# A change to a kernel

A Trainium2 kernel in raw Bass. Each change is traced through the code before it is run; then its result is given, and at the end why.

## The inputs

From the reference program:

~~~python
D_MODEL = 1024
BATCH = 1
SEQ = 512
DEPTH = 2
N_MIXERS = 2
N_POOL_LAYERS = (DEPTH + 1) // 2
N_ATTN_LAYERS = DEPTH // 2
POOL_WINDOWS = (2, 4, 8, 16)
N_POOL_GROUPS = len(POOL_WINDOWS)
POOL_GC = D_MODEL // N_POOL_GROUPS
HEAD_DIM = 64
N_HEADS = D_MODEL // HEAD_DIM
N_KV_HEADS = 4
N_GROUPS = N_HEADS // N_KV_HEADS
WINDOW = 128
BLOCK = 128
QKV_DIM = (N_HEADS + 2 * N_KV_HEADS) * HEAD_DIM
D_FF = 2816
CONV_W = 3
RMS_EPS = 1e-6
DEPTH_2 = 1
N_MIXERS_2 = 4
D_FF_2 = 4 * D_MODEL
CONV_KERNEL = 31
SHORT_CONV = 3
FOX_HEADS = 16
FOX_HEAD_DIM = D_MODEL // FOX_HEADS
Q_BLOCK = 128
GLA_HEADS = 4
GLA_DK = D_MODEL // 2
GLA_DV = D_MODEL
GLA_DK_HEAD = GLA_DK // GLA_HEADS
GLA_DV_HEAD = GLA_DV // GLA_HEADS
GLA_GATE_RANK = 16
GLA_TAU = 16.0
GLA_CHUNK = 64
_drawn_inputs = setup_inputs
def setup_inputs(seed=0):
    out = dict(first_inputs(seed))
    for name, value in second_inputs(seed + 1).items():
        if name != "x":
            out[name + "_2"] = value
    return out
def setup_inputs(seed=0):
    import zlib
    import numpy as np
    out = dict(_drawn_inputs(seed))
    spreads = {}
    factors = {'attn_b_qkv': 3.691,
     'attn_sinks': 3.156,
     'ffn_conv_b': 3.04,
     'a_b_in_2': 4.511,
     'a_ln_b_2': 5.132,
     'a_b_out_2': 3.093}
    for name, (base, spread) in spreads.items():
        noise = np.random.default_rng([zlib.crc32(name.encode()), seed]).standard_normal(out[name].shape)
        drawn = base * np.exp(spread * noise) if base else spread * noise
        out[name] = jnp.asarray(drawn.astype(out[name].dtype))
    for name, factor in factors.items():
        out[name] = (out[name] * factor).astype(out[name].dtype)
    return out
~~~

## The kernel

This version passes the check below. Parts that the changes do not touch are left out, as marked.

~~~python
from contextlib import ExitStack
import numpy as np
import concourse.bass as bass
from concourse import mybir
F32 = mybir.dt.float32
F32R = mybir.dt.float32r
ALU = mybir.AluOpType
ACT = mybir.ActivationFunctionType
AX_X = mybir.AxisListType.X
P = 128
D = 1024
T = 512
C = D // P
NBLK = T // P
EPS = 1e-6
WINDOWS = (2, 4, 8, 16)
PAD = max(WINDOWS)
HEADS, KV, HD = 16, 4, 64
REP = HEADS // KV
FF_PAIRS = 2816 // P
FF_PARTS = (8, 8, 6)
MLP_PARTS = (8, 8, 8, 8)
TAPS = 31
PE_TAPS = (9, 8, 7, 7, 7, 7, 12, 13)
POOL_TAPS = (11, 11, 11, 11, 11, 11, 10, 5)
LATE_TAPS = (4, 5, 6, 6, 6, 6, 1, 0)
PARTS = 6
SLOTS = 4
AHEAD = 3
KT = 8
MASKED = -1.0e30
VEC_PARTS = [("pool_b", C), ("pool_scale", C), ("g_mix0", C), ("g_mix1", C), ("g_ffn0", C), ("g_ffn1", C),
             ("g_final", C), ("g_mix2", C), ("g_mlp2", C), ("b_qkv", 12), ("b_in", 2 * C), ("conv_b", C),
             ("ln_g", C), ("ln_b", C), ("b_out", C), ("sinks", HEADS), ("glu", 2 * FF_PAIRS * 8),
             ("conv_w", C * TAPS)]
VEC = {}
_at = 0
for _name, _n in VEC_PARTS:
    VEC[_name] = _at
    _at += _n
VEC_COLS = _at
CST_DIST, CST_INV, CST_ID = 0, 2 * P, 2 * P + PAD
CST_COLS = CST_ID + P
class Phase:
    def __init__(self, name, weights, units, tiles, unit, chain):
        self.name, self.weights, self.units, self.tiles = name, weights, units, tiles
        self.unit, self.chain = unit, chain
        self.end_chain = chain + (2 * units if name == "pool" else units)
def plan(w):
    phases, unit, chain = {}, 0, 0
    def add(name, weights, units, tiles):
        nonlocal unit, chain
        phases[name] = ph = Phase(name, weights, units, tiles, unit, chain)
        unit, chain = unit + units, ph.end_chain
    def add_mlp(kind, parts, per_part):
        order = [("up", 0)]
        for q in range(1, len(parts)):
            order += [("up", q), ("down", q - 1)]
        order.append(("down", len(parts) - 1))
        for what, q in order:
            if what == "up":
                add(f"{kind}_up{q}", w[f"{kind}_up{q}"], per_part * parts[q], C)
            else:
                add(f"{kind}_down{q}", w[f"{kind}_down{q}"], C, parts[q])
    add("pool", w["pool"], 4, 4)
    add_mlp("ffn0", FF_PARTS, 2)
    add("qkv", w["qkv"], 12, C)
    add("wo", w["wo"], C, C)
    add_mlp("ffn1", FF_PARTS, 2)
    add("ain", w["ain"], 2 * C, C)
    add("aout", w["aout"], C, C)
    add_mlp("mlp", MLP_PARTS, 1)
    return phases, unit, chain
def row(t, c):
    if isinstance(c, int):
        return t[:, c, :]
    return t[:, bass.ds(c, 1), :].rearrange("p o n -> p (o n)")
def col(t, e):
    return t[:, e:e + 1] if isinstance(e, int) else t[:, bass.ds(e, 1)]
def run(eng, step, n, peel_first=False, peel_last=False):
    lo, hi = int(peel_first), n - int(peel_last)
    if peel_first:
        step(0)
    if hi - lo == 1:
        step(lo)
    elif hi > lo:
        with eng.Fori(lo, hi) as i:
            step(i)
    if peel_last:
        step(n - 1)
def build(nc, xT, vec_in, cst_in, w_in, out):
    ph, UNITS, CHAINS = plan(w_in)
    order = list(ph.values())
    with ExitStack() as ctx:
        def sb(name, shape, dt=F32, scope=ctx):
            return scope.enter_context(nc.sbuf_tensor(name, shape, dt))
        def sem(name):
            return ctx.enter_context(nc.semaphore(name))
        res = sb("res", [P, C, T])
        with ExitStack() as own:
            bias = sb("bias", [P, HEADS, 2 * P], F32, own)
        xh = sb("xh", [P, C, T], F32R)
        xl = sb("xl", [P, C, T], F32R)
        raw = sb("raw", [P, SLOTS, KT * P])
        whi = sb("whi", [P, SLOTS, KT * P], F32R)
        wlo = sb("wlo", [P, SLOTS, KT * P], F32R)
        vec = sb("vec", [P, VEC_COLS])
        cst = sb("cst", [P, CST_COLS])
        ones = sb("ones", [P, P])
        eps = sb("eps", [P, 5])
        gfm = sb("gfm", [P, C])
        pbs = sb("pbs", [P, C])
        r1 = sb("r1", [P, T])
        rms = sb("rms", [P, T])
        rinv = sb("rinv", [P, T])
        ssum = sb("ssum", [P, 2, T])
        sq = sb("sq", [P, 2, T])
        u = sb("u", [P, 4, 2 + T])
        tmp = sb("tmp", [P, 4, T])
        gate = sb("gate", [P, 2, T])
        prod = sb("prod", [P, 2, T])
        with ExitStack() as own:
            ahi = sb("ahi", [P, 2, 8, T], F32R, own)
            alo = sb("alo", [P, 2, 8, T], F32R, own)
        with ExitStack() as own:
            zp = sb("zp", [P, 12, 2, PAD + T], F32, own)
        with ExitStack() as own:
            ohi = sb("ohi", [P, C, T], F32R, own)
        with ExitStack() as own:
            qkvT = sb("qkvT", [P, 12, T], F32, own)
            olo = sb("olo", [P, C, T], F32R, own)
            vt = sb("vt", [P, NBLK, 2, P], F32, own)
            prob = sb("prob", [P, 3, REP, 2 * P], F32, own)
            pT = sb("pT", [P, 2, 2, REP * P], F32, own)
            oq = sb("oq", [P, 2, REP * HD], F32, own)
            stat = sb("stat", [P, 6, NBLK * KV, REP], F32, own)
        with ExitStack() as own:
            ylo = sb("ylo", [P, C, T], F32R, own)
            yhi = sb("yhi", [P, C, T], F32R, own)
        with ExitStack() as own:
            hv = sb("hv", [P, C, T], F32, own)
            hc = sb("hc", [P, 2, TAPS - 1 + T], F32, own)
            hch = sb("hch", [P, 2, TAPS - 1 + T], F32R, own)
            hcl = sb("hcl", [P, 2, TAPS - 1 + T], F32R, own)
            dgh = sb("dgh", [P, 2, max(PE_TAPS) * P], F32R, own)
            dgl = sb("dgl", [P, 2, max(PE_TAPS) * P], F32R, own)
            cwh = sb("cwh", [P, C * TAPS], F32R, own)
            cwl = sb("cwl", [P, C * TAPS], F32, own)
            tapped = sb("tapped", [P, PARTS, T], F32, own)
        bank = [ctx.enter_context(nc.psum_tensor(f"bank{b}", [P, T], F32)) for b in range(8)]
        acc = bank[0:4]
        norm = bank[4:6]
        taps = bank[5]
        x_in = [sem(f"x_in{q}") for q in range(4)]
        head_loaded = sem("head_loaded")
        vec_loaded = sem("vec_loaded")
        cst_loaded = sem("cst_loaded")
        w_loaded = [sem(f"w_loaded{s}") for s in range(SLOTS)]
        hi_done = sem("hi_done")
        lo_done = sem("lo_done")
        chain_done = sem("chain_done")
        acc_free = sem("acc_free")
        setup = sem("setup")
        xh_ready = sem("xh_ready")
        xl_ready = sem("xl_ready")
        sq_ready = sem("sq_ready")
        sq_odd = sem("sq_odd")
        ssum_ready = sem("ssum_ready")
        norm_done = sem("norm_done")
        rms_ready = sem("rms_ready")
        rinv_ready = sem("rinv_ready")
        slide = sem("slide")
        pool_slide = sem("pool_slide")
        res_biased = sem("res_biased")
        pooled = sem("pooled")
        tap2_done = sem("tap2_done")
        tap1_done = sem("tap1_done")
        tap0_done = sem("tap0_done")
        gate_ready = sem("gate_ready")
        prod_ready = sem("prod_ready")
        act_hi = sem("act_hi")
        act_lo = sem("act_lo")
        qkv_ready = sem("qkv_ready")
        vT_done = sem("vT_done")
        v_ready = sem("v_ready")
        scores_done = sem("scores_done")
        bias_ready = sem("bias_ready")
        biased = sem("biased")
        max_steps = sem("max_steps")
        exp_done = sem("exp_done")
        den_steps = sem("den_steps")
        pT_done = sem("pT_done")
        pT_ready = sem("pT_ready")
        pv_done = sem("pv_done")
        o_scaled = sem("o_scaled")
# ... lines 196 to 221 left out
        stored = sem("stored")
        ident = cst[:, CST_ID:CST_ID + P]
        def v(name, e=0):
            return col(vec, VEC[name] + e)
        def bias_of(h):
            return gate[:, h // 2, (h % 2) * 2 * P:(h % 2 + 1) * 2 * P] if h < REP else bias[:, h, :]
        def square_of(c):
            return sq[:, c] if c < 2 else tmp[:, c - 2] if c < 6 else gate[:, c - 6]
        tok = slice(PAD, PAD + T)
        def doublings(g):
            pair = 4 + 2 * g
            steps, src, shift, dst = [], g, 1, pair
            while shift < WINDOWS[g]:
                steps.append((src, dst, shift))
                src, shift, dst = dst, 2 * shift, 2 * pair + 1 - dst
            return steps
        NORMS = ["pool", "ffn0", "qkv", "ffn1", "ain", "mlp"]
        GAIN = {"pool": "g_mix0", "ffn0": "g_ffn0", "qkv": "g_mix1", "ffn1": "g_ffn1", "mlp": "g_mlp2"}
        X = {name: C * k for k, name in enumerate(NORMS)}
        SS = {"qkv": 1, "ffn1": 10, "ain": 19, "mlp": 19 + 17}
        SQ = {"ffn0": 4, "qkv": 12, "ffn1": 20, "ain": 28, "mlp": 44}
        ND = {"qkv": 0, "ffn1": 1, "ain": 2, "mlp": 4}
        RR = {"pool": 0, "ffn0": 1, "qkv": 2, "ffn1": 3, "ain": 4, "mlp": 7}
# ... lines 245 to 254 left out
        def used(unit):
            return 2 * unit + 2 if isinstance(unit, int) and unit < 4 else unit + 5
        def loads(base, i, k):
            return 16 * (i + (base + k) // SLOTS + 1)
        block = ctx.enter_context(nc.Block())
        @block.sync
        def _(sp):
            def load(p, i, k):
# ... lines 263 to 273 left out
                if free is not None:
                    sp.wait_ge(lo_done, free)
                sp.dma_start(raw[:, k, 0:p.tiles * P], src).then_inc(w_loaded[k], 16)
            for p in order:
                run(sp, lambda i: [load(p, i, k) for k in range(SLOTS)], p.units // SLOTS)
            last = ph["mlp_down3"]
            for c in range(C):
                sp.wait_ge(acc_free, last.chain + c + 1)
                sp.dma_start(out[:, c, :], res[:, c, :]).then_inc(stored, 16)
            sp.wait_ge(stored, 16 * C)
        @block.gpsimd
        def _(pool):
            for c in range(0, C, 2):
                pool.wait_ge(x_in[c // 2], 16)
                if c >= 2:
                    pool.wait_ge(sqsum_done, c - 1)
                nc.gpsimd.tensor_tensor(sq[:, 0, :], res[:, c, :], res[:, c, :], ALU.mult)\
                    .then_inc(sq_ready, 1)
            pool.wait_ge(setup, 1)
# ... lines 293 to 302 left out
            def add_squares(name):
                per = 2 if name == "ain" else 1
                for n in range(per * C):
                    which, buf = (n % 2, n % 2) if name == "ain" else (0, n % 2)
                    pool.wait_ge(sq_ready, SQ[name] + n + 1)
                    pool.wait_ge(ssum_ready, SS[name] + n + 1)
                    nc.gpsimd.tensor_tensor(ssum[:, which, :], ssum[:, which, :], sq[:, buf, :], ALU.add)\
                        .then_inc(ssum_ready, 1)
            add_squares("qkv")
            pool.wait_ge(cst_loaded, 16)
            pool.wait_ge(prod_ready, FF_PAIRS)
            for h in range(HEADS):
                if h == REP:
                    pool.wait_ge(chain_done, ph["qkv"].end_chain)
                slope = float(np.float32(2.0 ** (-8.0 / HEADS * (h + 1))))
                nc.gpsimd.tensor_scalar(bias_of(h), cst[:, CST_DIST:CST_DIST + 2 * P], slope * HD ** 0.5,
                                        None, ALU.mult).then_inc(bias_ready, 1)
            add_squares("ffn1")
            add_squares("ain")
            made = adds = 0
            for c in range(C):
                if c >= 2:
                    pool.wait_ge(hv_ready, c - 1)
                for k in range(1, POOL_TAPS[c]):
                    a = tapped[:, made % PARTS, :] if k == 1 else prod[:, c % 2, :]
                    pool.wait_ge(tapped_ready, made + k + 1)
                    if k > 1:
                        pool.wait_ge(tapped_steps, adds)
                    nc.gpsimd.tensor_tensor(prod[:, c % 2, :], a, tapped[:, (made + k) % PARTS, :], ALU.add)\
                        .then_inc(tapped_steps, 1)
                    adds += 1
# ... lines 334 to 338 left out
        def _(pe):
            def three(out_, hi, lo, mh, ml, first, last):
                nc.tensor.matmul(out_, hi, mh, start=first, stop=False)
                nc.tensor.matmul(out_, hi, ml, start=False, stop=False)
                return nc.tensor.matmul(out_, lo, mh, start=False, stop=last)
            def chain(p, i, k, hi, lo):
                chain_no = p.chain + SLOTS * i + k
                pe.wait_ge(lo_done, p.unit + SLOTS * i + k + 1)
                pe.wait_ge(acc_free, chain_no - 3)
                for t in range(p.tiles):
                    w = slice(t * P, (t + 1) * P)
                    mm = three(acc[k][:], whi[:, k, w], wlo[:, k, w], hi[:, t, :], lo[:, t, :],
                               t == 0, t == p.tiles - 1)
                mm.then_inc(chain_done, 1)
            def first_chains(name, norm_name, n=2):
# ... lines 354 to 360 left out
                for t in range(C):
# ... lines 362 to 371 left out
                    for k in range(n):
                        mm = three(acc[k][:], whi[:, k, w], wlo[:, k, w], xh[:, t, :], xl[:, t, :],
                                   t == 0, t == C - 1)
                        if t == C - 1:
                            mm.then_inc(chain_done, 1)
            def sum_features(name, which=0):
                adds = 17 if name == "ain" else 9
                pe.wait_ge(ssum_ready, SS[name] + adds)
                if which == 0:
                    pe.wait_ge(rms_ready, RR[name])
                nc.tensor.matmul(norm[which][:], ones[:], ssum[:, which, :], start=True, stop=True)\
                    .then_inc(norm_done, 1)
            def sum_square(count, c):
                pe.wait_ge(sq_ready, count + c + 1)
                mm = nc.tensor.matmul(norm[0][:], ones[:], sq[:, c % 2, :], start=(c == 0), stop=(c == C - 1))
                mm.then_inc(sqsum_done, 1)
            def project(name, first, peel_last=False):
                p = ph[name]
                def step(i):
                    peeled = first is not None and isinstance(i, int) and i == 0
                    n = 2 if peeled else 0
                    if peeled:
                        first_chains(name, first, n)
                    for k in range(n, SLOTS):
                        chain(p, i, k, xh, xl)
                run(pe, step, p.units // SLOTS - int(peel_last), peel_first=first is not None)
            def down(name, buf, acts_before):
                p = ph[name]
                pe.wait_ge(act_lo, acts_before + p.tiles)
                run(pe, lambda i: [chain(p, i, k, ahi[:, buf], alo[:, buf]) for k in range(SLOTS)],
                    C // SLOTS)
            def feed_forward(kind, parts):
                for q in range(len(parts)):
                    project(f"{kind}_up{q}", kind if q == 0 else None)
                    if q:
                        down(f"{kind}_down{q - 1}", (q - 1) % 2, act0[f"{kind}_up{q - 1}"])
                q = len(parts) - 1
                down(f"{kind}_down{q}", q % 2, act0[f"{kind}_up{q}"])
            pe.wait_ge(setup, 1)
            for c in range(C):
                if c % 2:
                    pe.wait_ge(sq_odd, c // 2 + 1)
                else:
                    pe.wait_ge(sq_ready, c // 2 + 1)
                nc.tensor.matmul(norm[0][:], ones[:], sq[:, c % 2, :], start=(c == 0), stop=(c == C - 1))\
                    .then_inc(sqsum_done, 1)
            for g in range(4):
                pe.wait_ge(lo_done, g + 1)
                for o in range(2):
# ... lines 421 to 423 left out
                    for t in range(2):
                        pe.wait_ge(xl_ready, 2 * g + t + 1)
                        w = slice((2 * o + t) * P, (2 * o + t + 1) * P)
                        mm = three(acc[c % 4][:], whi[:, g, w], wlo[:, g, w], xh[:, 2 * g + t, :],
                                   xl[:, 2 * g + t, :], t == 0, t == 1)
                    mm.then_inc(chain_done, 1)
# ... lines 430 to 434 left out
            STEPS = [(n, g) for n in range(NBLK) for g in range(KV)]
            def keys(n):
                return P if n == 0 else 0
            def scores(s):
                n, g = STEPS[s]
                k0, half = keys(n), slice(HD * (g % 2), HD * (g % 2) + HD)
                if s >= 2:
                    pe.wait_ge(biased, REP * (s - 1))
                for i in range(REP):
                    o = (i % 2) * 2 * P
                    mm = nc.tensor.matmul(acc[2 * (s % 2) + i // 2][:, o + k0:o + 2 * P],
                                          qkvT[half, 4 * (g // 2) + i, n * P:(n + 1) * P],
                                          qkvT[half, 8 + g // 2, (n - 1) * P + k0:(n + 1) * P],
                                          start=True, stop=True)
                mm.then_inc(scores_done, 1)
            def transposes(s):
                n, _ = STEPS[s]
                pe.wait_ge(exp_done, s + 1)
                if s >= 1:
                    pe.wait_ge(pT_ready, s)
                for b in range(keys(n) // P, 2):
                    for i in range(REP):
                        mm = nc.tensor.transpose(bank[4 + b][:, i * P:(i + 1) * P],
                                                 prob[:, s % 3, i, b * P:(b + 1) * P], ident)
                mm.then_inc(pT_done, 1)
# ... lines 460 to 473 left out
            def out_transposes(s):
                pe.wait_ge(o_scaled, s + 1)
                if s == 0:
                    pe.wait_ge(v_ready, 2)
                else:
                    pe.wait_ge(o_lo, s)
                for j in range(2):
                    mm = nc.tensor.transpose(bank[7][:, j * P:(j + 1) * P], oq[:, s % 2, j * P:(j + 1) * P], ident)
                mm.then_inc(oT_done, 1)
# ... lines 483 to 495 left out
            def wo_tiles(chunks):
                for t in chunks:
                    pe.wait_ge(o_lo, last - 2 + t // 2)
                    w = slice(t * P, (t + 1) * P)
                    for k in range(2):
                        mm = three(acc[k][:], whi[:, k, w], wlo[:, k, w], ohi[:, t, :], olo[:, t, :],
                                   t == 0, t == C - 1)
                        if t == C - 1:
                            mm.then_inc(chain_done, 1)
# ... lines 505 to 525 left out
            def convolve(c):
                b = c % 2
                pe.wait_ge(hcl_ready, c + 1)
                pe.wait_ge(diag_ready, c + 1)
                if c >= 2:
                    pe.wait_ge(hv_ready, c - 1)
                for k in range(PE_TAPS[c]):
                    w = slice(k * P, (k + 1) * P)
                    mm = three(bank[6 + b][:], dgh[:, b, w], dgl[:, b, w], hch[:, b, k:k + T],
                               hcl[:, b, k:k + T], k == 0, k == PE_TAPS[c] - 1)
                mm.then_inc(conv_done, 1)
            def feature_sum(c):
                if c == 0:
                    pe.wait_ge(rms_ready, RR["ain"] + 2)
                pe.wait_ge(hv_ready, c + 1)
                mm = nc.tensor.matmul(norm[0][:], ones[:], hv[:, c, :], start=(c == 0), stop=(c == C - 1))
                if c == C - 1:
                    mm.then_inc(mean_done, 1)
# ... lines 544 to 555 left out
            for sem_, count, c in ((xcsq_ready, 1, 0), (xcsq_ready, 2, 1), (early_pair, 1, 2), (late_sums, 3, 4)):
                pe.wait_ge(sem_, count)
                mm = nc.tensor.matmul(norm[1][:], ones[:], square_of(c), start=(c == 0), stop=(c == 4))
            mm.then_inc(sqsum_done, 1)
            p = ph["aout"]
            pe.wait_ge(lo_done, p.unit + 2)
            pe.wait_ge(acc_free, p.chain - 2)
            for t in range(C):
                pe.wait_ge(ln_lo, t + 1)
                w = slice(t * P, (t + 1) * P)
                for k in range(2):
                    mm = three(acc[k][:], whi[:, k, w], wlo[:, k, w], yhi[:, t, :], ylo[:, t, :],
                               t == 0, t == C - 1)
                    if t == C - 1:
# ... lines 570 to 574 left out
        def _(act):
            def split_hi(base, i, k, tiles=KT):
                if isinstance(i, int) and base + SLOTS * i + k >= UNITS:
                    return
                s, unit = k % SLOTS, base + SLOTS * i + k
                act.wait_ge(w_loaded[s], loads(base, i, k))
                if not (isinstance(unit, int) and unit < SLOTS):
                    act.wait_ge(chain_done, used(unit - SLOTS))
                nc.scalar.activation(whi[:, s, 0:tiles * P], raw[:, s, 0:tiles * P], ACT.Copy)\
                    .then_inc(hi_done, 1)
            def prepare(name, c, buf, reads_done):
                if name == "ain":
                    gain = col(gfm, c)
                else:
                    gain = v(GAIN[name], c)
                if name in SS:
                    act.wait_ge(ssum_ready, SS[name] + (1 + 2 * c if name == "ain" else c))
                if reads_done:
                    act.wait_ge(chain_done, reads_done)
                nc.scalar.activation(row(xh, c), row(res, c), ACT.Copy, scale=gain).then_inc(xh_ready, 1)
                if name == "pool":
                    return
                if name == "ain":
                    nc.scalar.activation(sq[:, 0, :], row(res, c), ACT.Square).then_inc(sq_ready, 1)
                    nc.scalar.activation(sq[:, 1, :], row(res, c), ACT.Square, scale=v("g_final", c))\
                        .then_inc(sq_ready, 1)
                else:
                    nc.scalar.activation(sq[:, buf, :], row(res, c), ACT.Square).then_inc(sq_ready, 1)
            def root(name, which=0):
                if name == "ffn0":
                    act.wait_ge(sqsum_done, 2 * C)
                else:
                    act.wait_ge(norm_done, ND[name] + 1)
                nc.scalar.activation(rms[:], norm[which][:], ACT.Sqrt, scale=1.0 / D, bias=eps[:, 0:1])\
                    .then_inc(rms_ready, 1)
            def finish(name, norm_name, reads_done):
                p = ph[name]
                def step(i):
                    for k in range(SLOTS):
                        split_hi(p.unit, i, k + AHEAD)
                        act.wait_ge(acc_free, p.chain + SLOTS * i + k + 1)
                        prepare(norm_name, SLOTS * i + k, k % 2, reads_done)
                run(act, step, C // SLOTS)
            def plain(name, peel_last=False):
                p = ph[name]
                run(act, lambda i: [split_hi(p.unit, i, k + AHEAD) for k in range(SLOTS)], p.units // SLOTS,
                    peel_last=peel_last)
            def ffn_up(name, layer, buf, first, buffer_free):
                p = ph[name]
                pair_base, act_base, q0 = pair0[name], act0[name], pair0[name] % FF_PAIRS
                def step(i):
                    for b in range(2):
                        pair = pair_base + 2 * i + b
                        for j in range(2):
# ... lines 629 to 634 left out
                            act.wait_ge(vec_loaded, 16)
                            nc.scalar.activation(tmp[:, k, :], u[:, k, 2:2 + T], ACT.Identity,
                                                 scale=col(vec, par + 2), bias=col(vec, par + 3))\
                                .then_inc(tap2_done, 1)
                        act.wait_ge(tap0_done, 2 * pair + 2)
                        nc.scalar.activation(gate[:, b, :], tmp[:, 2 * b + 1, :], ACT.Silu)\
                            .then_inc(gate_ready, 1)
                        act.wait_ge(prod_ready, act_base + 2 * i + b + 1)
                        act.wait_ge(chain_done, buffer_free)
                        nc.scalar.activation(row(ahi[:, buf], 2 * i + b), prod[:, b, :], ACT.Copy)\
                            .then_inc(act_hi, 1)
                run(act, step, p.units // SLOTS, peel_first=bool(first))
            def mlp_up(name, buf, first, buffer_free):
                p, act_base = ph[name], act0[name]
                def step(i):
                    for k in range(SLOTS):
                        split_hi(p.unit, i, k + AHEAD)
                        if first and isinstance(i, int) and i == 0 and k == 0:
                            root(first)
                        act.wait_ge(prod_ready, act_base + SLOTS * i + k + 1)
                        act.wait_ge(chain_done, buffer_free)
                        nc.scalar.activation(row(ahi[:, buf], SLOTS * i + k), tmp[:, k, :], ACT.Copy)\
                            .then_inc(act_hi, 1)
                run(act, step, p.units // SLOTS, peel_first=bool(first))
# ... lines 659 to 673 left out
            head = VEC["glu"]
            act.dma_start(vec[:, 0:head], vec_in[:, 0:head]).then_inc(head_loaded, 16)
            for q in range(4):
                act.dma_start(res[:, 2 * q:2 * q + 2, :], xT[:, 2 * q:2 * q + 2, :]).then_inc(x_in[q], 16)
            act.dma_start(vec[:, head:], vec_in[:, head:]).then_inc(vec_loaded, 16)
            act.dma_start(cst[:], cst_in).then_inc(cst_loaded, 16)
            act.wait_ge(setup, 1)
            nc.scalar.activation(eps[:, 2:3], eps[:, 0:1], ACT.Sqrt)
            act.wait_ge(setup, 2)
            act.wait_ge(head_loaded, 16)
            for c in range(C):
                if c % 2 == 0:
                    act.wait_ge(x_in[c // 2], 16)
                if c % 2:
                    if c >= 2:
                        act.wait_ge(sqsum_done, c - 1)
                    nc.scalar.activation(sq[:, 1, :], res[:, c, :], ACT.Square).then_inc(sq_odd, 1)
                prepare("pool", c, c % 2, 0)
                if c in (1, 3, 5, 6):
                    split_hi(0, 0, (1, 3, 5, 6).index(c), 4)
            act.wait_ge(sqsum_done, C)
            nc.scalar.activation(rms[:], norm[0][:], ACT.Sqrt, scale=1.0 / D, bias=eps[:, 0:1])\
                .then_inc(rms_ready, 1)
            for c in range(C):
                act.wait_ge(xl_ready, c + 1)
                nc.scalar.activation(res[:, c, :], res[:, c, :], ACT.Identity, bias=col(pbs, c))\
                    .then_inc(res_biased, 1)
                if c in (1, 3, 5):
# ... lines 702 to 709 left out
            def qkv_step(i):
                for k in range(SLOTS):
                    split_hi(p.unit, i, k + AHEAD)
                    if isinstance(i, int) and i + k == 0:
                        root("qkv")
                    m = SLOTS * i + k
                    if isinstance(i, int) and m == p.units - 1:
                        exps(0)
                    act.wait_ge(acc_free, p.chain + m + 1)
                    act.wait_ge(vec_loaded, 16)
                    nc.scalar.activation(row(qkvT, m), tmp[:, k, :], ACT.Identity, bias=v("b_qkv", m))\
                        .then_inc(qkv_ready, 1)
            def copy_v(pr):
                act.wait_ge(vT_done, pr + 1)
                nc.scalar.activation(vt[:, :, pr, :], bank[6 + pr][:].rearrange("p (n d) -> p n d", n=NBLK),
                                     ACT.Copy).then_inc(v_ready, 1)
            def exps(s):
                k0 = P if s // KV == 0 else 0
                act.wait_ge(max_steps, 2 * (s + 1))
                for i in range(REP):
                    a = prob[:, s % 3, i, k0:2 * P]
                    nc.scalar.activation(a, a, ACT.Exp, bias=stat[:, 1, s, i:i + 1],
                                         accum_out=stat[:, 3, s, i:i + 1])
                nc.scalar.activation(stat[:, 4, s, :], stat[:, 2, s, :], ACT.Exp).then_inc(exp_done, 1)
            def copy_pT(s):
                b0 = 1 if s // KV == 0 else 0
                act.wait_ge(pT_done, s + 1)
                if s >= 2:
                    act.wait_ge(pv_done, s - 1)
                for b in range(b0, 2):
                    last = nc.scalar.activation(pT[:, s % 2, b, :], bank[4 + b][:], ACT.Copy)
                last.then_inc(pT_ready, 1)
            def out_hi(s):
                n, g = s // KV, s % KV
                act.wait_ge(oT_done, s + 1)
                nc.scalar.activation(ohi[:, 2 * g:2 * g + 2, n * P:(n + 1) * P],
                                     bank[7][:, 0:2 * P].rearrange("p (j q) -> p j q", j=2), ACT.Copy)\
                    .then_inc(o_hi, 1)
# ... lines 748 to 759 left out
            feed_forward("ffn1", FF_PARTS, 1, "ain")
            nc.scalar.activation(cwh[:], vec[:, VEC["conv_w"]:VEC["conv_w"] + C * TAPS], ACT.Copy)\
                .then_inc(taps_split, 1)
            p = ph["ain"]
            def diagonals(c):
                if c >= 2:
                    act.wait_ge(conv_done, c - 1)
                for k in range(PE_TAPS[c]):
                    e = c * TAPS + k
                    nc.scalar.activation(dgh[:, c % 2, k * P:(k + 1) * P], ident, ACT.Copy,
                                         scale=cwh[:, e:e + 1].bitcast(F32))
                    last = nc.scalar.activation(dgl[:, c % 2, k * P:(k + 1) * P], ident, ACT.Copy,
                                                scale=cwl[:, e:e + 1])
                last.then_inc(diag_ready, 1)
            def products(c, ks):
                for k in ks:
                    n = sum(POOL_TAPS[:c]) + k
                    if n >= PARTS:
                        m = n - PARTS
                        cm = next(j for j in range(C) if m < sum(POOL_TAPS[:j + 1]))
                        act.wait_ge(tapped_steps, sum(POOL_TAPS[:cm]) - cm + max(m - sum(POOL_TAPS[:cm]), 1))
                    tap = PE_TAPS[c] + k
                    nc.scalar.activation(tapped[:, n % PARTS, :], hc[:, c % 2, tap:tap + T], ACT.Identity,
                                         scale=v("conv_w", c * TAPS + tap),
                                         bias=v("conv_b", c) if k == 0 else 0.0).then_inc(tapped_ready, 1)
            nc.scalar.activation(eps[:, 3:4], eps[:, 0:1], ACT.Sqrt)
            for c in range(C):
                if c < C - 1:
                    split_hi(p.unit, 0, 2 * c + AHEAD)
                if c == 0:
                    act.wait_ge(rinv_ready, 6)
                    nc.scalar.activation(rms[:], rinv[:], ACT.Sqrt, scale=1.0 / D, bias=eps[:, 1:2])\
                        .then_inc(rms_ready, 1)
                    nc.scalar.activation(r1[:], norm[0][:], ACT.Sqrt, scale=1.0 / D, bias=eps[:, 0:1])\
                        .then_inc(rms_ready, 1)
                    act.wait_ge(taps_split, 2)
                    diagonals(0)
                act.wait_ge(acc_free, p.chain + 2 * c + 2)
                nc.scalar.activation(gate[:, c % 2, :], tmp[:, 2 * (c % 2) + 1, :], ACT.Sigmoid,
                                     bias=v("b_in", C + c)).then_inc(sig_ready, 1)
                if c < C - 1:
# ... lines 801 to 815 left out
            products(C - 1, range(PARTS, POOL_TAPS[C - 1]))
            nc.scalar.activation(eps[:, 4:5], eps[:, 0:1], ACT.Sqrt)
            for c in range(C):
                act.wait_ge(xc_ready, c + 1)
                nc.scalar.activation(square_of(c), hv[:, c, :], ACT.Square).then_inc(xcsq_ready, 1)
            act.wait_ge(sqsum_done, 2 * C + 1)
            nc.scalar.activation(rms[:], norm[1][:], ACT.Sqrt, scale=1.0 / D, bias=eps[:, 0:1]).then_inc(rms_ready, 1)
            for c in range(C):
                act.wait_ge(ln_scaled, c + 1)
# ... lines 825 to 831 left out
        def _(dve):
            V = nc.vector
            def split_lo(base, i, k, tiles=KT):
                if isinstance(i, int) and base + SLOTS * i + k >= UNITS:
                    return
                s = k % SLOTS
                dve.wait_ge(hi_done, base + SLOTS * i + k + 1)
                V.tensor_tensor(wlo[:, s, 0:tiles * P], raw[:, s, 0:tiles * P],
                                whi[:, s, 0:tiles * P].bitcast(F32), ALU.subtract).then_inc(lo_done, 1)
            def prepare(name, c):
                gain = col(gfm, c) if name == "ain" else v(GAIN[name], c)
                dve.wait_ge(xh_ready, X[name] + c + 1)
                V.scalar_tensor_tensor(row(xl, c), row(res, c), gain, row(xh, c).bitcast(F32),
                                       op0=ALU.mult, op1=ALU.subtract).then_inc(xl_ready, 1)
            def invert(name, k0):
                dve.wait_ge(rms_ready, RR[name] + 1)
                V.reciprocal(rinv[:], rms[:]).then_inc(rinv_ready, 1)
                if name in SS:
                    V.memset(ssum[:], 0.0).then_inc(ssum_ready, 1)
                dve.wait_ge(rinv_ready, k0)
            def add_residual(p, i, k):
                c = SLOTS * i + k
                dve.wait_ge(chain_done, p.chain + c + 1)
                V.tensor_tensor(row(res, c), acc[k][:], row(res, c), ALU.add).then_inc(acc_free, 1)
            def finish(name, norm_name, out_bias=None):
                p = ph[name]
# ... lines 858 to 872 left out
            def plain_down(name, peel_last=False):
                p = ph[name]
                def step(i):
                    for k in range(SLOTS):
                        split_lo(p.unit, i, k + AHEAD)
                        add_residual(p, i, k)
                run(dve, step, C // SLOTS, peel_last=peel_last)
            def ffn_up(name, layer, buf, first, rinv_count):
                p = ph[name]
                pair_base, act_base, q0 = pair0[name], act0[name], pair0[name] % FF_PAIRS
                def step(i):
                    for b in range(2):
# ... lines 885 to 889 left out
                        for j in range(2):
                            k = 2 * b + j
                            dve.wait_ge(chain_done, p.chain + SLOTS * i + k + 1)
                            V.tensor_tensor(u[:, k, 2:2 + T], acc[k][:], rinv[:], ALU.mult).then_inc(acc_free, 1)
                        for shift, done, before in ((1, tap1_done, tap2_done), (0, tap0_done, tap1_done)):
                            for j in range(2):
# ... lines 896 to 909 left out
            def mlp_up(name, buf, first, rinv_count):
                p, act_base = ph[name], act0[name]
                def step(i):
                    for k in range(SLOTS):
# ... lines 914 to 917 left out
                        dve.wait_ge(chain_done, p.chain + SLOTS * i + k + 1)
                        V.tensor_tensor(u[:, k, 2:2 + T], acc[k][:], rinv[:], ALU.mult).then_inc(acc_free, 1)
                        dve.wait_ge(acc_free, p.chain + SLOTS * i + k + 1)
                        V.scalar_tensor_tensor(tmp[:, k, :], u[:, k, 2:2 + T], 0.0, u[:, k, 2:2 + T],
# ... lines 922 to 944 left out
            V.memset(zp[:, :, :, 0:PAD], 0.0).then_inc(setup, 1)
            V.memset(ssum[:, 0, :], 0.0).then_inc(ssum_ready, 1)
            V.memset(ssum[:, 1, :], 0.0).then_inc(ssum_ready, 1)
            dve.wait_ge(head_loaded, 16)
            V.tensor_tensor(pbs[:], vec[:, VEC["pool_b"]:VEC["pool_b"] + C],
                            vec[:, VEC["pool_scale"]:VEC["pool_scale"] + C], ALU.mult)
            V.tensor_tensor(gfm[:], vec[:, VEC["g_final"]:VEC["g_final"] + C],
                            vec[:, VEC["g_mix2"]:VEC["g_mix2"] + C], ALU.mult).then_inc(setup, 1)
            for c in range(C):
                prepare("pool", c)
# ... lines 955 to 958 left out
            def stepped(ins):
                nonlocal steps
                steps += 1
                ins.then_inc(slide, 1)
                dve.wait_ge(slide, steps)
            def project_out(g):
                for c in (2 * g, 2 * g + 1):
                    dve.wait_ge(chain_done, c + 1)
                    V.tensor_tensor(zp[:, g, c % 2, tok], acc[c % 4][:], rinv[:], ALU.mult).then_inc(acc_free, 1)
            def window_sums(g):
                dve.wait_ge(acc_free, 2 * g + 2)
                for src, dst, shift in doublings(g):
                    stepped(V.tensor_tensor(zp[:, dst, :, tok], zp[:, src, :, tok],
                                            zp[:, src, :, PAD - shift:PAD - shift + T], ALU.add))
# ... lines 973 to 1004 left out
            def qkv_step(i):
                for k in range(SLOTS):
                    split_lo(p.unit, i, k + AHEAD)
                    if isinstance(i, int) and SLOTS * i + k == p.units - 1:
                        front(0)
                    if isinstance(i, int) and i + k == 0:
                        invert("qkv", 3)
                    dve.wait_ge(chain_done, p.chain + SLOTS * i + k + 1)
                    if not (isinstance(i, int) and i == 0):
                        dve.wait_ge(qkv_ready, SLOTS * i + k - 3)
                    V.tensor_tensor(tmp[:, k, :], acc[k][:], rinv[:], ALU.mult).then_inc(acc_free, 1)
            def front(s):
                k0, g = P if s // KV == 0 else 0, s % KV
# ... lines 1018 to 1045 left out
            def out_lo(s):
                n, g = s // KV, s % KV
                at = (slice(None), slice(2 * g, 2 * g + 2), slice(n * P, (n + 1) * P))
                dve.wait_ge(o_hi, s + 1)
                V.tensor_tensor(olo[at], bank[7][:, 0:2 * P].rearrange("p (j q) -> p j q", j=2),
                                ohi[at].bitcast(F32), ALU.subtract).then_inc(o_lo, 1)
# ... lines 1052 to 1068 left out
            LATE_START = 2
            def own_taps(c):
                return range(PE_TAPS[c] + POOL_TAPS[c], TAPS - LATE_TAPS[c])
            def late_taps(c):
                return range(TAPS - LATE_TAPS[c], TAPS)
            def own_tap(c, n, k):
                x, w = hc[:, c % 2, k:k + T], v("conv_w", c * TAPS + k)
                if n == 0:
                    V.tensor_scalar(taps[:], x, w, None, ALU.mult).then_inc(tap_steps, 1)
                    return
                dve.wait_ge(tap_steps, sum(len(own_taps(j)) for j in range(c)) + n)
                V.scalar_tensor_tensor(hv[:, c, :] if n == len(own_taps(c)) - 1 else taps[:], x, w, taps[:],
                                       op0=ALU.mult, op1=ALU.add).then_inc(tap_steps, 1)
            def late_tap(c, n, k):
                x, w, at = hc[:, c % 2, k:k + T], v("conv_w", c * TAPS + k), bank[6 + c % 2][:]
                if n == 0:
                    dve.wait_ge(conv_done, c + 1)
                else:
                    dve.wait_ge(late_steps, sum(LATE_TAPS[:c]) + c + n)
                V.scalar_tensor_tensor(at, x, w, at, op0=ALU.mult, op1=ALU.add).then_inc(late_steps, 1)
            def collect(c):
                dve.wait_ge(tapped_steps, sum(POOL_TAPS[:c + 1]) - c - 1)
                dve.wait_ge(tap_steps, sum(len(own_taps(j)) for j in range(c + 1)))
                V.tensor_tensor(hv[:, c, :], prod[:, c % 2, :], hv[:, c, :], ALU.add).then_inc(late_steps, 1)
                dve.wait_ge(late_steps, sum(LATE_TAPS[:c + 1]) + c + 1)
                dve.wait_ge(conv_done, c + 1)
                V.tensor_tensor(hv[:, c, :], bank[6 + c % 2][:], hv[:, c, :], ALU.add).then_inc(hv_ready, 1)
            for c in range(C):
                b = c % 2
                if c == 0:
                    split_lo(p.unit, 0, AHEAD)
                    dve.wait_ge(norm_done, ND["ain"] + 2)
                    V.tensor_scalar(rinv[:], norm[0][:], EPS, None, ALU.mult).then_inc(rinv_ready, 1)
                    dve.wait_ge(rinv_ready, 5)
                    V.tensor_tensor(rinv[:], norm[1][:], rinv[:], ALU.add).then_inc(rinv_ready, 1)
                    V.memset(ssum[:], 0.0).then_inc(ssum_ready, 1)
                    dve.wait_ge(rms_ready, RR["ain"] + 1)
                    V.reciprocal(rinv[:], rms[:]).then_inc(rinv_ready, 1)
                    dve.wait_ge(rinv_ready, 7)
                for j in range(2):
                    k = 2 * b + j
                    dve.wait_ge(chain_done, p.chain + 2 * c + j + 1)
                    V.tensor_tensor(tmp[:, k, :], acc[k][:], rinv[:], ALU.mult).then_inc(acc_free, 1)
                if 0 < c < C - 1:
                    split_lo(p.unit, 0, 2 * c + AHEAD)
# ... lines 1114 to 1116 left out
                V.scalar_tensor_tensor(hc[:, b, TAPS - 1:TAPS - 1 + T], tmp[:, 2 * b, :], v("b_in", c),
                                       gate[:, b, :], op0=ALU.add, op1=ALU.mult).then_inc(hc_ready, 1)
                dve.wait_ge(hc_ready, c + 2)
                own, late = own_taps(c), late_taps(c - 1) if c else []
# ... lines 1121 to 1145 left out
            dve.wait_ge(rms_ready, RR["mlp"])
            V.reciprocal(rinv[:], rms[:]).then_inc(rinv_ready, 1)
            dve.wait_ge(rinv_ready, 8)
            for c in range(C):
                V.tensor_tensor(hv[:, c, :], hv[:, c, :], rinv[:], ALU.mult).then_inc(ln_scaled, 1)
                if c >= 2:
                    dve.wait_ge(ln_hi, c - 1)
                    V.tensor_tensor(ylo[:, c - 2, :], hv[:, c - 2, :], yhi[:, c - 2, :].bitcast(F32),
                                    ALU.subtract).then_inc(ln_lo, 1)
            for c in (C - 2, C - 1):
                dve.wait_ge(ln_hi, c + 1)
                V.tensor_tensor(ylo[:, c, :], hv[:, c, :], yhi[:, c, :].bitcast(F32), ALU.subtract)\
                    .then_inc(ln_lo, 1)
            V.reciprocal(r1[:], r1[:]).then_inc(rinv_ready, 1)
            dve.wait_ge(rinv_ready, 9)
            finish("aout", "mlp", out_bias="b_out")
            feed_forward("mlp", MLP_PARTS, None, None, 10)
def _units(w):
    k, n = w.shape
    return np.ascontiguousarray(w.reshape(k // P, P, n // P, P).transpose(2, 1, 0, 3).reshape(n // P, P, k))
def _cols(v_):
    return v_.reshape(-1, P).T
def kernel(**inputs):
# ... lines 1169 to 1183 left out
    def by_head(t):
        return t.reshape(t.shape[:-1] + (HEADS, HD))[..., heads, :].reshape(t.shape)
# ... lines 1186 to 1208 left out
    vec = np.ascontiguousarray(np.concatenate([parts[name] for name, _ in VEC_PARTS], axis=1))
# ... lines 1210 to 1212 left out
    cst = np.ascontiguousarray(np.concatenate([near, inv, np.eye(P, dtype=np.float32)], axis=1))
# ... lines 1214 to 1216 left out
    aps = {k: nc.dram_tensor(k, t.shape, F32, kind="ExternalInput").ap() for k, t in arrays.items()}
    out = nc.dram_tensor("outT", (P, C, T), F32, kind="ExternalOutput").ap()
# ... lines 1219 to 1223 left out
~~~

## The check

Each version is built for the chip and then run in the instruction-level simulator with its race detector on. The run must end, and the outputs must be finite and agree with the reference within bounds. A version can fail by a data race, a semaphore race, a deadlock, NaN or inf, wrong values, a read of memory that it has not written, or a refusal by the build. The simulator fills memory that was never written with NaN and refuses most reads of bytes that still belong to an earlier tile. The race detector takes semaphore waits and drains, with what follows from them, as order. Queue order serves between TensorE's matmuls and transposes, except in the row-tile case below; on another engine it does not order a compute instruction's write after an earlier compute instruction's read, whatever the distance. It also counts as data races, when nothing orders them, two engines on one PSUM bank and 32-partition quadrant, reads included; two matmuls from different row tiles of one tiling mode into one bank and quadrant; and two Pool instructions in which different Q7 cores both read or both write the same 16 partitions, the cores being counted from each operand's start partition. A wait on an engine's compute instruction covers its earlier compute instructions. Most reads of SBUF or PSUM bytes last written under another tensor's name are refused, padding included.

## Change 1, to the kernel above

~~~diff
--- before.py
+++ after.py
@@ -29,6 +29,7 @@
 AHEAD = 3
 KT = 8
 MASKED = -1.0e30
+OVERLAY = 17520
 VEC_PARTS = [("pool_b", C), ("pool_scale", C), ("g_mix0", C), ("g_mix1", C), ("g_ffn0", C), ("g_ffn1", C),
              ("g_final", C), ("g_mix2", C), ("g_mlp2", C), ("b_qkv", 12), ("b_in", 2 * C), ("conv_b", C),
              ("ln_g", C), ("ln_b", C), ("b_out", C), ("sinks", HEADS), ("glu", 2 * FF_PAIRS * 8),
@@ -96,29 +97,12 @@
             return scope.enter_context(nc.sbuf_tensor(name, shape, dt))
         def sem(name):
             return ctx.enter_context(nc.semaphore(name))
-        res = sb("res", [P, C, T])
+        whi = sb("whi", [P, SLOTS, KT * P], F32R)
+        wlo = sb("wlo", [P, SLOTS, KT * P], F32R)
         with ExitStack() as own:
             bias = sb("bias", [P, HEADS, 2 * P], F32, own)
         xh = sb("xh", [P, C, T], F32R)
         xl = sb("xl", [P, C, T], F32R)
-        raw = sb("raw", [P, SLOTS, KT * P])
-        whi = sb("whi", [P, SLOTS, KT * P], F32R)
-        wlo = sb("wlo", [P, SLOTS, KT * P], F32R)
-        vec = sb("vec", [P, VEC_COLS])
-        cst = sb("cst", [P, CST_COLS])
-        ones = sb("ones", [P, P])
-        eps = sb("eps", [P, 5])
-        gfm = sb("gfm", [P, C])
-        pbs = sb("pbs", [P, C])
-        r1 = sb("r1", [P, T])
-        rms = sb("rms", [P, T])
-        rinv = sb("rinv", [P, T])
-        ssum = sb("ssum", [P, 2, T])
-        sq = sb("sq", [P, 2, T])
-        u = sb("u", [P, 4, 2 + T])
-        tmp = sb("tmp", [P, 4, T])
-        gate = sb("gate", [P, 2, T])
-        prod = sb("prod", [P, 2, T])
         with ExitStack() as own:
             ahi = sb("ahi", [P, 2, 8, T], F32R, own)
             alo = sb("alo", [P, 2, 8, T], F32R, own)
@@ -147,6 +131,24 @@
             cwh = sb("cwh", [P, C * TAPS], F32R, own)
             cwl = sb("cwl", [P, C * TAPS], F32, own)
             tapped = sb("tapped", [P, PARTS, T], F32, own)
+        sb("overlay", [P, OVERLAY])
+        res = sb("res", [P, C, T])
+        raw = sb("raw", [P, SLOTS, KT * P])
+        vec = sb("vec", [P, VEC_COLS])
+        cst = sb("cst", [P, CST_COLS])
+        ones = sb("ones", [P, P])
+        eps = sb("eps", [P, 5])
+        gfm = sb("gfm", [P, C])
+        pbs = sb("pbs", [P, C])
+        r1 = sb("r1", [P, T])
+        rms = sb("rms", [P, T])
+        rinv = sb("rinv", [P, T])
+        ssum = sb("ssum", [P, 2, T])
+        sq = sb("sq", [P, 2, T])
+        u = sb("u", [P, 4, 2 + T])
+        tmp = sb("tmp", [P, 4, T])
+        gate = sb("gate", [P, 2, T])
+        prod = sb("prod", [P, 2, T])
         bank = [ctx.enter_context(nc.psum_tensor(f"bank{b}", [P, T], F32)) for b in range(8)]
         acc = bank[0:4]
         norm = bank[4:6]
~~~

### Trace

1. Hunk 1 adds `OVERLAY = 17520`. Hunk 2 puts `whi` and `wlo` before `bias`/`xh`/`xl` and removes `res`, `raw`, `vec`, `cst` and the small work tensors down to `prod` from that place. Hunk 3 adds `sb("overlay", [P, OVERLAY])` after the scoped groups and then allocates the removed tensors in `ctx`. No instruction, semaphore or PSUM bank changes; only SBUF addresses do.

2. How the places are formed. Each `with ExitStack() as own` block closes at once, so its bytes are released and the next allocation begins at the same base. `bias` (16·256·4 = 16384 bytes) therefore lies on `xh` (8·512·4 = 16384), exactly as before. Its sharing, with `pool.wait_ge(chain_done, ph["qkv"].end_chain)` before `h == REP`, is unaltered.

3. After `xl` the base is 4·16384 = 65536. Every group now begins there. Formerly nothing lived above the groups; now `res` stands right above `overlay`, at 65536 + 17520·4 = 135616. Is 70080 bytes as large as the largest group?

4. Group sizes per partition:
   - `ahi`+`alo`: 2·32768 = 65536.
   - `zp`: 12·2·528·4 = 50688.
   - `ohi`: 16384; `ylo`+`yhi`: 32768.
   - attention: 24576 + 16384 + 4096 + 12288 + 8192 + 2048 + 1536 = 69120.
   
   These fit under 70080.

5. Convolution group: `hv` 16384; `hc`, `hch`, `hcl` each 2·542·4 = 4336, together 13008; `dgh`, `dgl` each 2·13·128·4 = 13312, together 26624; `cwh`, `cwl` each 248·4 = 992, together 1984; `tapped` 6·512·4 = 12288. The sum is 16384 + 13008 + 26624 + 1984 + 12288 = 70288. That exceeds 70080 by 208 bytes without padding. Rounding 4336 to 4352 makes it 70336, 256 bytes over.

6. Which bytes meet? `tapped` is the last tensor, so the tail of slot 5 (elements 460 to 511, or 448 to 511 with padding) lies on `res[:, 0, 0:52]` (or 0:64). All earlier members end below `overlay`'s end.

7. Is slot 5 written? `products(0, ...)` has n = k, `POOL_TAPS[0]` = 11, so n = 5 writes `tapped[:, 5, :]` in full, 512 columns. n = 11, which is c = 1 with k = 0, writes it again, and so on through n up to 80 (the pool taps total 81). The last n with n % 6 = 5 is 77. The write is certain.

8. Is `res` chunk 0 needed afterwards? `finish("aout", "mlp", out_bias="b_out")` has its DVE body left out, but the residual has to come from `res`. Its Act half calls `prepare("mlp", ...)`, which reads `row(res, c)`. Beyond that, `mlp_down` phases run `V.tensor_tensor(row(res, c), acc[k][:], row(res, c), ALU.add)`, and `out` is stored from `res`. No printed line between the convolution and `finish` writes `res`.

9. Could the overlap be a data race before that? Earlier readers of `res` are the `ain` prepares. Act's xh copy leads through `xh_ready`, `xl_ready`, `chain_done` and `acc_free` back to Act. Its Square reads lead through `sq_ready`, `ssum_ready`, `norm_done` and `rinv_ready` (6), for which Act waits before any `products`. DVE's `xl` reads precede the `acc_free` increments that Act waits for. The tapped writes are thus ordered after these reads.

10. In the other direction, Pool waits for `tapped_ready`, DVE's `collect` waits for `tapped_steps`, and every later DVE step follows. DVE's read of `res` in `finish` is ordered after the last write of slot 5. Pool's reads of slot 5 are finished by the same wait. So printed lines show no unordered pair; the contents are simply overwritten.

11. Space near the limit: above `overlay` come 16384 + 16384 + 2992 + 1600 + 512 + 20 + 32 + 32 + 6144 + 4096 + 4096 + 8224 + 8192 + 4096 + 4096 = 76900, about 76928 padded. The total is 65536 + 70080 + 76928 = 212544. The Trainium skill's SBUF page leaves about 208 KiB, 212992, usable. It fits, 256 bytes smaller than the padded earlier total of 212800. The build has no reason to refuse on size.

12. Weighing. The reserve is too small by 208 to 256 bytes, so `tapped` slot 5 overwrites the start of `res` chunk 0 on every schedule. The first later read of that chunk, at the `aout` residual, meets bytes last written under the name `tapped`, which the check refuses before wrong sums can reach the output. Wrong values would be the second reading; a race is less likely. The forecast is a refused read of another tensor's bytes.

Verdict before the run: it reads memory that it has not written, or goes out of bounds (chance of passing: 3 in 100).

### Result

The version read memory that it had not written, or went out of bounds.

~~~text
RuntimeError: Attempt to read data for sbuf tensor res (id: 34) accessed memory that's potentially conflicting with
  - tapped (line 97, 
~~~

## Trying a fix

Steps 5, 6 and 12 found this fault. The message's `res` (id: 34) is the read tensor and `tapped` the conflicting one; line 97 belongs to `tapped`'s entry, which is cut there. `OVERLAY = 17520` reserves 70080 bytes, but the padded convolution group needs 70336, or 17584 fp32 columns.

~~~diff
--- before.py
+++ after.py
@@ -30,5 +30,5 @@
 KT = 8
 MASKED = -1.0e30
-OVERLAY = 17520
+OVERLAY = 17584
 VEC_PARTS = [("pool_b", C), ("pool_scale", C), ("g_mix0", C), ("g_mix1", C), ("g_ffn0", C), ("g_ffn1", C),
              ("g_final", C), ("g_mix2", C), ("g_mlp2", C), ("b_qkv", 12), ("b_in", 2 * C), ("conv_b", C),
~~~

At 17584 columns `overlay` ends where padded `tapped` ends, so `res` begins above every group. The next largest group, attention, needs only 69120 bytes. The total becomes 65536 + 70336 + 76928 = 212800 bytes, the size before the change. Overlaps among the groups keep their relative places. The remaining risks are a padding rule coarser than 32 bytes and an unseen allocation, both unlikely since the original fitted. Chance of passing: 96 in 100.

The patched version passed the check.

The run confirms that 70336 bytes suffice and that the build accepts the total; the patched version was not run on a chip. The patch cures the fault: `res` now starts above every group, no order is added, and the new layout of the change stays. It gives up 256 bytes of space. It does not show that 70336 bytes is the smallest reserve that would pass; the first run shows only that 70080 is too small. `OVERLAY` remains a hand-written figure that `PE_TAPS` or `PARTS` can outgrow.

## Why change 1 failed

The deciding rule comes from the check's text, which refuses a read of bytes last written under another tensor's name; the sizes come from the code. In the first kernel `res` lay below all the groups, out of reach, and nothing was allocated above the largest one. A chip would be harmed too: by the code's addresses the convolution taps replace 64 residual values per partition (52 if tensors were not padded), and these feed the output.

The trace in hindsight. The forecast was right. Steps 5 and 6 decided it, and both hold. The padded figure, which the trace kept open beside the plain one, is the size that the patched version reserves; its passing does not tell an overlap of 64 elements from one of 52. Step 11's total recounts correctly, and the result shows that the build accepted the size. Steps 8 and 12 rested on the left-out vector half of `finish` for the first later read; the message confirms a read of `res` that meets bytes of `tapped`, but not which instruction made it. Step 10 leaned on the wait in `collect`, whose calls are not printed; no race was reported before the refused read, and none in the patched version.

To carry over. When a hand-written constant reserves the space that several released groups share, add up the largest group in bytes, with the allocator's rounding of each tensor, and compare it with the reserve. If the reserve is short, find which tensor lies above it and whether it is still live when the tail of the group is written.
